# Mixer layer with gated delta rule, attention and layer-norm tail

A Trainium2 kernel in Tile, and a series of changes to it. Each change is traced through the code, then its result is given.

The kernel streams 714 weight chunks through `prep`, which loads `raw` by DMA, rounds it to `wh` on ScalarE and puts the remainder in `wl` on VectorE; each product is then three matmuls accumulated in PSUM and kept in program order. `wh`, `wl` and `raw` have three slots each, and `free`, `used` and `ready` count which places may be refilled, with four more places taken from finished `xh`/`xl` tiles at the end. `mixer` runs 28 groups of 16 chunks on x, while generators in `fg` and `bg` (convolution, delta rule, attention) are paced by the `slot()` calls inside `mm`. Their outputs go to DRAM tiles `yd` or stay on chip, and `ysplit` reloads the DRAM ones as the left operand of the `w2` groups. `tail` adds the residual, applies the first norm, runs the `w3` groups with the embedding gate and finishes with the second norm and the stores.

## The inputs

The reference program's inputs, by name, type and shape:

~~~text
x: float32 [1, 256, 4096]
p: float32 [1, 1, 256, 256]
w_in: float32 [1, 4096, 14400]
conv_w: float32 [1, 5, 4096]
a_log: float32 [1, 2, 16]
dt_bias: float32 [1, 2, 16]
gdn_norm_w: float32 [1, 128]
w_out: float32 [1, 4096, 4096]
ln1_g: float32 [1, 4096]
ln1_b: float32 [1, 4096]
w_ple_gate: float32 [1, 4096, 4096]
w_ple_up: float32 [1, 256, 4096]
ln2_g: float32 [1, 4096]
ln2_b: float32 [1, 4096]
~~~

## The kernel

This version passes the check below. Parts that the changes do not touch are left out, as marked.

~~~python
from contextlib import ExitStack
from functools import partial
import numpy as np
import concourse.bass as bass
import concourse.tile as tile
from concourse import mybir
F32 = mybir.dt.float32
F32R = mybir.dt.float32r
I32 = mybir.dt.int32
AF = mybir.ActivationFunctionType
ALU = mybir.AluOpType
AX = mybir.AxisListType
PSUM = bass.MemoryType.PSUM
P = 128
SEQ = 256
D = 4096
KT = D // P
NC = 512
KC = 2
NCH = KT // KC
NPAIR = 4
ALPHA = float(2.0 ** 0.25)
ISQ = float(128.0 ** -0.5)
L2_EPS = 1e-6
RMS_EPS = 1e-6
LN_EPS = 1e-5
PACE = 1.1
ZB = 1
def _const_layout():
    off, o = {}, 0
    for name, n in (
        ("ident", 128), ("m1", 256), ("m2", 256), ("lnc", 512), ("cos", 256), ("sin", 256),
        ("up32", 32), ("i32", 32), ("quad", 4), ("one", 2),
    ):
        off[name] = (o, n)
        o += n
    return off, o
COFF, CLEN = _const_layout()
def _constants():
# ... lines 40 to 59 left out
    c["one"] = np.ones((P, 2))
    return np.ascontiguousarray(np.concatenate([np.asarray(c[n], np.float32) for n in COFF], 1))
class Kernel:
    def __init__(self, tc, a, out):
        self.tc, self.nc, self.a, self.out = tc, tc.nc, a, out
        self.fg, self.bg = [], []
        self.free, self.used, self.ready = [None] * 3, [], []
    def mmul(self, out, **kw):
        self.tc.keep_in_program_order(self.nc.tensor.matmul(out, **kw))
    def trans(self, out, in_, ident):
        self.tc.keep_in_program_order(self.nc.tensor.transpose(out, in_, ident))
    def slot(self):
        for q in (self.fg, self.bg):
            if not q:
                continue
            q[0][1] -= 1
            while q and q[0][1] <= 0:
                try:
                    q[0][1] = next(q[0][0])
                except StopIteration:
                    q.pop(0)
            if self.fg:
                break
    def later(self, gen, q=None):
        (self.bg if q is None else q).append([gen, 1])
    def drain(self):
        while self.bg or self.fg:
            self.slot()
    def prep(self):
        self.free += self.used
        self.used.clear()
        if not self.wq:
            return
        place = self.free.pop(0)
        src, shape = self.wq.pop(0)
        nc = self.nc
        raw = self.wp.tile([P, KC * NC], F32, tag="raw", name="raw", bufs=3)
        nc.sync.dma_start(raw, src)
        if place is None:
            wh = self.wp.tile([P, KC * NC], F32R, tag="wh", name="wh", bufs=3)
            wl = self.wp.tile([P, KC * NC], F32R, tag="wl", name="wl", bufs=3)
        else:
            wh = self.xp.tile([P, KC * NC], F32R, tag=f"xh{place}", name="wh")
            wl = self.xp.tile([P, KC * NC], F32R, tag=f"xl{place}", name="wl")
        nc.scalar.copy(wh, raw)
        nc.vector.tensor_tensor(wl, raw, wh.bitcast(F32), op=ALU.subtract)
        m = shape[1]
        self.ready.append((place, [w.rearrange("p (k n) -> p k n", n=m) for w in (wh, wl)]))
    def chunk(self):
        self.fill()
        return self.take()
    def fill(self):
        while self.wq and self.free + self.used:
            self.prep()
    def take(self):
        place, w = self.ready.pop(0)
        self.used.append(place)
        return w
    def mm(self, accs, w, lhs, kts, first, last, ts=(0, 1), n=slice(0, NC)):
        wh, wl = w
        for j, kt in enumerate(kts):
            for t in ts:
                h, l = lhs(kt, t)
                s = first and j == 0
                e = last and j == len(kts) - 1
                self.mmul(accs[t][:, n], lhsT=h, rhs=wh[:, j, n], start=s, stop=False)
                self.mmul(accs[t][:, n], lhsT=h, rhs=wl[:, j, n], start=False, stop=False)
                self.mmul(accs[t][:, n], lhsT=l, rhs=wh[:, j, n], start=False, stop=e)
            self.slot()
    def group(self, lhs, accs=None, chunks=range(NCH), first=True, last=True, hook=None):
        accs = accs or self.accs()
        chunks = list(chunks)
        for c in chunks:
            self.mm(accs, self.chunk(), lhs, [2 * c, 2 * c + 1],
                    first and c == chunks[0], last and c == chunks[-1])
            if hook:
                hook(c)
        return accs
    def accs(self):
        return [self.pa.tile([P, NC], F32, tag="acc", name="acc") for _ in range(2)]
    def ps(self, *dims):
        t = self.pm.tile([P, NC], F32, tag="mx", name="mx")
        if len(dims) == 2:
            return t.rearrange("p (a b) -> p a b", b=dims[1])[:, :dims[0]]
        if len(dims) == 3:
            return t.rearrange("p (a b c) -> p a b c", b=dims[1], c=dims[2])[:, :dims[0]]
        return t
    def split(self, h, l, src):
        self.nc.scalar.copy(h, src)
        self.nc.vector.tensor_tensor(l, src, h.bitcast(F32), op=ALU.subtract)
    def rsqrt(self, x, n, pool, name="rs"):
        nc = self.nc
        tile = lambda k, dt=F32: pool.tile([P, n], dt, tag=name + k, name=name + k, bufs=2)
        hi, y0, t, t2, y1, r = tile("i", I32), tile("y", I32), tile("t"), tile("u"), tile("f"), tile("r")
        V = nc.vector
        V.tensor_scalar(hi, x.bitcast(I32), 1, None, op0=ALU.logical_shift_right)
        V.tensor_scalar(y0, hi, -1.0, float(0x5F3759DF), op0=ALU.mult, op1=ALU.add)
        y = y0.bitcast(F32)
        V.tensor_tensor(t, y, y, op=ALU.mult)
        V.scalar_tensor_tensor(t, t, -0.1875, x, op0=ALU.mult, op1=ALU.mult)
        V.scalar_tensor_tensor(y1, t, 0.5625, y, op0=ALU.add, op1=ALU.mult)
        V.tensor_tensor(t2, y1, y1, op=ALU.mult)
        V.scalar_tensor_tensor(t2, t2, 64.0 / 9, x, op0=ALU.mult, op1=ALU.mult)
        V.scalar_tensor_tensor(t, t2, -10.0 / 3, t2, op0=ALU.add, op1=ALU.mult)
        V.scalar_tensor_tensor(r, t, 5.0, y1, op0=ALU.add, op1=ALU.mult)
        return r
    def cst(self, name, *dims):
        o, n = COFF[name]
        t = self.consts[:, o:o + n]
        if len(dims) == 2:
            return t.rearrange("p (a b) -> p a b", b=dims[1])
        if len(dims) == 3:
            return t.rearrange("p (a b c) -> p a b c", b=dims[1], c=dims[2])
        return t
    def gates(self, acc):
        nc, cp, sp = self.nc, self.cp, self.mp
        tmp = sp.tile([P, 512], F32, tag="th", name="g_tmp", bufs=2)
        ab = tmp[:, 0:128].rearrange("p (a b) -> p a b", a=2)
        abT = sp.tile([64, SEQ], F32, tag="th", name="abT", bufs=2)
# ... lines 179 to 188 left out
        self.g = cp.tile([P, 2, 2, 16], F32, name="g")
        self.beta = cp.tile([P, 2, 2, 16], F32, name="beta")
        g2 = self.g.rearrange("p t d h -> p t (d h)")
        b2 = self.beta.rearrange("p t d h -> p t (d h)")
        V = nc.vector
# ... lines 194 to 214 left out
        self.gh = cp.tile([P, 2, 2, 16], F32R, name="gh")
        self.gl = cp.tile([P, 2, 2, 16], F32R, name="gl")
        self.split(self.gh, self.gl, self.g)
        self.m1r = cp.tile([P, 2, P], F32R, name="m1r")
# ... lines 219 to 226 left out
        self.E = cp.tile([P, 4, 16], F32, name="E")
        self.nEd = cp.tile([P, 2, 16], F32, name="nEd")
# ... lines 229 to 231 left out
    def conv_silu(self, nat, base, i, dst):
# ... lines 233 to 238 left out
        cv = mp.tile([P, 2, SEQ], F32, tag="cv", name="cv", bufs=1)
# ... lines 240 to 249 left out
        th = mp.tile([P, 2, SEQ], F32, tag="th", name="th", bufs=2)
# ... lines 251 to 253 left out
    def gdn_kq(self, st, p, nat):
        nc, mp = self.nc, self.mp
        st.kqT = mp.tile([P, 2, 2, SEQ], F32, tag="kqT", name="kqT", bufs=1)
        for kh in range(2):
            yield from self.conv_silu(nat, p * 8, 2 * kh, st.kqT[:, kh])
        sq = mp.tile([P, 8, P], F32, tag="Q", name="sq", bufs=2)
# ... lines 260 to 265 left out
        S = mp.tile([P, 8], F32, tag="st_S", name="st_S", bufs=2)
# ... lines 267 to 269 left out
        st.vsc = mp.tile([P, 2, 2, 2], F32, tag="st_v", name="st_v", bufs=2)
        nc.vector.scalar_tensor_tensor(st.vsc.rearrange("p a b c -> p (a b c)"), S, 0.5, rs, op0=ALU.mult, op1=ALU.mult)
        r2 = mp.tile([P, 2, 2, 2], F32, tag="st_r2", name="st_r2", bufs=2)
        nc.vector.tensor_tensor(r2.rearrange("p a b c -> p (a b c)"), rs, rs, op=ALU.mult)
        st.rq = mp.tile([P, 2, 2, 2], F32, tag="st_q", name="st_q", bufs=2)
        nc.vector.tensor_scalar(st.rq.rearrange("p a b c -> p (a b c)"), rs, ISQ, None, op0=ALU.mult)
        st.c = mp.tile([P, 2, 2, 4], F32, tag="st_c", name="st_c", bufs=2)
# ... lines 277 to 281 left out
        st.ce = mp.tile([P, 2, 4], F32, tag="st_ce", name="st_ce", bufs=2)
# ... lines 283 to 285 left out
    def gdn_v(self, st, p, nat):
        nc, mp = self.nc, self.mp
        ident = self.cst("ident")
        st.V = mp.tile([P, 2, 4, P], F32, tag="V", name="V", bufs=1)
        for kh in range(2):
            vT = mp.tile([P, 2, SEQ], F32, tag="kqm", name="vT", bufs=2)
# ... lines 292 to 299 left out
    def delta(self, st, p, os_):
        nc, mp = self.nc, self.mp
        m2 = self.cst("m2", 2, P)
        KH = range(2)
# ... lines 304 to 307 left out
        for kh in KH:
            kq = st.kqT[:, kh]
            kx = mp.tile([P, 6, P], F32, tag="kx", name="kx", bufs=2)
            kd.append(kx[:, 0:2])
            ko.append(kx[:, 2:6].rearrange("p (j a) c -> p j a c", a=2))
            kqm.append(mp.tile([P, 2, 2, P], F32, tag="kqm", name="kqm", bufs=2))
# ... lines 314 to 322 left out
        for kh in KH:
            for d in range(2):
                G = mp.tile([P, 2, 2, 2, P], F32R, tag=("X", "Y")[d], name="G", bufs=2)
                Gs.append(G)
                for k, gs in enumerate((self.gh, self.gl)):
                    for t in range(2):
                        for h in range(2):
                            nc.scalar.mul(G[:, k, t, h], m2[:, d], gs[:, t, d, hd[kh] + h:hd[kh] + h + 1].bitcast(F32))
                yield 2
        yield 1
        F, B, Q = [], [], []
        for kh in KH:
            fb = mp.tile([P, 2, 4, P], F32, tag="fb", name="fb", bufs=2)
            F.append(fb[:, 0])
            B.append(fb[:, 1])
            pf = self.ps(4, P)
            for d in range(2):
# ... lines 340 to 343 left out
            nc.vector.tensor_tensor(
                th(B[kh]), th(F[kh]), kd[kh].unsqueeze(2).to_broadcast([P, 2, 2, P]), op=ALU.mult)
            yield 1
        b32 = mp.tile([P, 2, 4, 32], F32, tag="b32", name="b32", bufs=1)
        bs = mp.tile([P, 2, 8, 32], F32, tag="bs", name="bs", bufs=1)
        z = mp.tile([P, 2, 8, 32], F32, tag="z", name="z", bufs=1)
        r = mp.tile([P, 2, 8, 32], F32, tag="r", name="r", bufs=1)
        cr = mp.tile([P, 2, 8, 32], F32, tag="cr", name="cr", bufs=1)
        for kh in KH:
# ... lines 353 to 355 left out
            for d in range(2):
                c = st.c[:, :, d, 2 * kh:2 * kh + 2].unsqueeze(3).to_broadcast([P, 2, 2, 32])
                nc.scalar.copy(th(cr[:, kh, 4 * d:4 * d + 4]), c)
        nc.vector.tensor_tensor(bs[:, :, 0:4], b32, cr[:, :, 0:4], op=ALU.mult)
        nc.vector.tensor_tensor(b32, b32, cr[:, :, 4:8], op=ALU.mult)
        for kh in KH:
            nc.vector.transpose(flat(bs[:, kh, 4:8]), flat(b32[:, kh]))
        all16 = lambda x: x.rearrange("p a b c -> p (a b) c")
        nc.vector.tensor_tensor(
            all16(bs), all16(bs), self.cst("up32").unsqueeze(1).to_broadcast([P, 16, 32]), op=ALU.mult)
        nc.vector.tensor_copy(all16(z), self.cst("i32").unsqueeze(1).to_broadcast([P, 16, 32]))
        yield 2
        zf, rf, bf = all16(z), all16(r), all16(bs)
        fill = []
        for kh in KH:
            Q.append(mp.tile([P, 2, 4, P], F32, tag="Q", name="Q", bufs=2))
            for d in range(2):
                fill.append((th(Q[kh][:, d]), th(F[kh]), kqm[kh][:, d].unsqueeze(2).to_broadcast([P, 2, 2, P])))
        due = 0.0
        for i in range(31, 0, -1):
            n = 32 - i
            nc.vector.stream_shuffle(rf[:, :, i:], zf[:, :, i:], mask=[i] * 32)
            if fill and n % 2:
                o_, a_, b_ = fill.pop()
                nc.vector.tensor_tensor(o_, a_, b_, op=ALU.mult)
                due += 0.6
            nc.vector.tensor_tensor(rf[:, :, i:], rf[:, :, i:], bf[:, :, i:i + 1].to_broadcast([P, 16, n]), op=ALU.mult)
            nc.vector.tensor_tensor(zf[:, :, i:], zf[:, :, i:], rf[:, :, i:], op=ALU.subtract)
            due += (0.5 + 0.07 * n) * PACE
            if due >= 1:
                yield int(due)
                due -= int(due)
        yield 1
        X = [mp.tile([P, 4, 2, P], F32, tag="X", name="X", bufs=2) for kh in KH]
        Y = [mp.tile([P, 4, 2, P], F32, tag="Y", name="Y", bufs=2) for kh in KH]
        quad = self.cst("quad").unsqueeze(1).unsqueeze(3).to_broadcast([P, 4, 4, 32])
        for kh in KH:
            nc.vector.transpose(flat(r[:, kh]), flat(z[:, kh]))
            nc.vector.tensor_tensor(bs[:, kh, 0:4], r[:, kh, 0:4], cr[:, kh, 0:4], op=ALU.mult)
            nc.vector.tensor_tensor(bs[:, kh, 4:8], z[:, kh, 4:8], cr[:, kh, 4:8], op=ALU.mult)
            for dst, parts in ((X[kh], (bs[:, kh, 0:4], bs[:, kh, 4:8])), (Y[kh], (r[:, kh, 4:8], z[:, kh, 0:4]))):
                for k, src in enumerate(parts):
                    nc.vector.tensor_tensor(
                        dst[:, :, k].rearrange("p n (q c) -> p n q c", c=32),
                        src.unsqueeze(2).to_broadcast([P, 4, 4, 32]), quad, op=ALU.mult)
                yield 2
        yield 1
        q4 = [slice(32 * q, 32 * q + 32) for q in range(4)]
        def runs(x, i):
            v = x[:, i]
            return bass.AP(tensor=v.tensor, offset=v.offset, ap=[list(v.ap[0]), [64, 2], [160, 2], [1, 32]])
        halves = lambda x, i: x[:, i].rearrange("p d (a c) -> p (d a) c", a=2)[:, 0:4:3]
        sub = lambda x, n: x.rearrange("p (a b c) -> p a b c", b=2, c=32) if n == 32 else x.rearrange("p (a c) -> p a c", a=2)
        for n, pick in ((32, runs), (64, halves)):
            S = []
            for kh in KH:
# ... lines 412 to 414 left out
                S.append(mp.tile([P, 4, P], F32, tag="S", name="S", bufs=2))
# ... lines 416 to 418 left out
            for kh in KH:
# ... lines 420 to 422 left out
                if n == 32:
# ... lines 424 to 428 left out
                    for k, rq, cq in ((1, 0, 1), (1, 2, 3), (0, 1, 0), (0, 3, 2)):
                        nc.scalar.mul(Y[kh][q4[rq], :, k, q4[cq]], pt[q4[rq], :, q4[cq]], -1.0)
                else:
                    nc.scalar.mul(Y[kh][0:64, :, 1, 64:128], pt[0:64, :, 64:128], -1.0)
                    nc.scalar.mul(Y[kh][64:128, :, 0, 0:64], pt[64:128, :, 0:64], -1.0)
# ... lines 434 to 437 left out
        DH = [(d, h) for d in range(2) for h in range(2)]
        wa, us = [], []
        for kh in KH:
# ... lines 441 to 443 left out
            wu = mp.tile([P, 2, 2, 2, P], F32, tag="X", name="wu", bufs=2)
# ... lines 445 to 453 left out
        for kh in KH:
# ... lines 455 to 459 left out
            vb.append(mp.tile([P, 2, 2, P], F32, tag="S", name="vb", bufs=2))
# ... lines 461 to 468 left out
        for kh in KH:
# ... lines 470 to 472 left out
            wb.append(mp.tile([P, 2, 2, P], F32, tag="kqm", name="wb", bufs=2))
# ... lines 474 to 485 left out
    def gdn_rest(self, st, p):
        nc, mp = self.nc, self.mp
        ident = self.cst("ident")
        ms = mp.tile([P, 2, 2, 2], F32, tag="ms", name="ms", bufs=2)
        os_ = [mp.tile([P, 2, 2, P], F32, tag=f"o{kh}", name="o", bufs=1) for kh in range(2)]
        yield from self.delta(st, p, os_)
        for kh in range(2):
            sq = mp.tile([P, P], F32, tag="sqo", name="sqo", bufs=2)
# ... lines 494 to 497 left out
        t1 = mp.tile([P, 2, 2, 2], F32, tag="f_t", name="f_t", bufs=1)
        f = mp.tile([P, 2, 2, 2], F32, tag="f_f", name="f_f", bufs=1)
# ... lines 500 to 508 left out
        yt = mp.tile([P, 4, SEQ], F32, tag="yt", name="yt", bufs=1)
# ... lines 510 to 527 left out
    def keep(self, i, yt):
        if i % 4 < 3:
            self.nc.sync.dma_start(self.yd[i], yt.rearrange("p a b -> p (a b)"))
        else:
            self.ylast[i] = yt
    def zgate(self, accs, zs):
        nc = self.nc
        for t in range(2):
            th = self.mp.tile([P, 2 * SEQ], F32, tag="th", name="thz", bufs=2)
            nc.scalar.activation(th, accs[t], AF.Tanh, scale=0.5)
            nc.vector.scalar_tensor_tensor(zs[:, t], th, 1.0, accs[t], op0=ALU.add, op1=ALU.mult)
            yield 1
    def rope(self, accs, dst):
        nc = self.nc
        cos, sin = self.cst("cos", 2, P), self.cst("sin", 2, 2, 64)
        for t in range(2):
            x = accs[t].rearrange("p (h d) -> p h d", d=P)
            d = dst[:, t].rearrange("p (h d) -> p h d", d=P)
            tmp = self.mp.tile([P, 4, P], F32, tag="th", name="rtmp", bufs=2)
# ... lines 547 to 553 left out
    def att_T(self, st, nat, name, scale):
        nc = self.nc
        ident = self.cst("ident")
        dst = self.mp.tile([P, 4, SEQ], F32, tag="fb", name=name + "T", bufs=2)
# ... lines 558 to 566 left out
    def att_scores(self, st):
# ... lines 568 to 571 left out
        st.den = mp.tile([P, 4, 2], F32, tag="den", name="den", bufs=2)
        def scores(h):
            ps = self.ps(2, SEQ)
            for t in range(2):
                self.mmul(ps[:, t], lhsT=st.q[:, h, t * P:(t + 1) * P], rhs=st.k[:, h], start=True, stop=True)
            sm = mp.tile([P, 2, SEQ], F32, tag="S", name="sm", bufs=2)
            nm = mp.tile([P, 2], F32, tag="nm", name="nm", bufs=2)
            nc.vector.tensor_tensor(sm, ps, lnc, op=ALU.add)
            nc.vector.tensor_reduce(nm, sm, axis=AX.X, op=ALU.max, negate=True)
            for t in range(2):
                nc.scalar.activation(sm[:, t], sm[:, t], AF.Exp, bias=nm[:, t:t + 1], accum_out=st.den[:, h, t:t + 1])
            return sm
        sms = []
        for h in range(5):
# ... lines 586 to 588 left out
            if h:
# ... lines 590 to 593 left out
                if h % 2:
                    pp = mp.tile([P, 2, 2, SEQ], F32, tag="X", name="pT", bufs=2)
# ... lines 596 to 598 left out
    def att_av(self, st, b):
# ... lines 600 to 602 left out
        rd = mp.tile([P, 4, 2], F32, tag="rd", name="rd", bufs=2)
        nc.vector.reciprocal(rd, st.den)
        yt = mp.tile([P, 4, SEQ], F32, tag="nat", name="yt", bufs=2)
        for hp in range(2):
# ... lines 607 to 614 left out
            yn = mp.tile([P, 2, 2, P], F32, tag="kqm", name="yn", bufs=2)
# ... lines 616 to 628 left out
    def build(self):
        nc, tc, a = self.nc, self.tc, self.a
        with ExitStack() as ctx:
            self.cp = ctx.enter_context(tc.tile_pool(name="cp", bufs=1))
            self.xp = ctx.enter_context(tc.tile_pool(name="xp", bufs=1))
            dp = ctx.enter_context(tc.tile_pool(name="dp", bufs=1, space=bass.MemoryType.DRAM))
            self.yd = {i: dp.tile([P, 4 * SEQ], F32, name=f"yd{i}") for i in (0, 1, 2, 4, 5, 6)}
            self.ylast = {}
            self.wp = ctx.enter_context(tc.tile_pool(name="wp", bufs=1))
            self.pa = ctx.enter_context(tc.tile_pool(name="pa", bufs=4, space=PSUM))
            self.pm = ctx.enter_context(tc.tile_pool(name="pm", bufs=4, space=PSUM))
            with tc.tile_pool(name="mp", bufs=1) as self.mp:
                self.mixer()
            with tc.tile_pool(name="lp", bufs=1) as self.lp:
                self.tail()
    def xtiles(self):
        h, l = {}, {}
        def new(i):
            h[i] = self.xp.tile([P, 4, SEQ], F32R, tag=f"xh{i}", name=f"xh{i}")
            l[i] = self.xp.tile([P, 4, SEQ], F32R, tag=f"xl{i}", name=f"xl{i}")
        lhs = lambda kt, t: (h[kt // 4][:, kt % 4, t * P:(t + 1) * P], l[kt // 4][:, kt % 4, t * P:(t + 1) * P])
        return h, l, lhs, new
    def mixer(self):
        nc, a = self.nc, self.a
        big = lambda name, g, cs=range(NCH): [(a[name][g, c], (KC, NC)) for c in cs]
        self.wq = big("w1", 0) + [(a["wab"][i], (16, 64)) for i in range(2)]
        for g in range(1, 28):
            self.wq += big("w1", g)
        parts = ([0, 1, 2, 3, 4, 5, 8, 9, 10, 11, 12, 13], [6, 7, 14, 15])
        for cs in parts:
            for g in range(2):
                self.wq += big("w2", g, cs)
        for g in range(2, 8):
            self.wq += big("w2", g)
        self.wq += [(a["wup"][g], (KC, NC)) for g in range(4)]
        for g in range(8):
            ws = big("w3", g)
            if 1 <= g < 5:
                ws.insert(3, (a["wup"][3 + g], (KC, NC)))
            self.wq += ws
        xh, xl, lhs, new = self.xtiles()
        accs = self.accs()
        self.consts = self.cp.tile([P, CLEN], F32, name="consts")
        self.convw = self.cp.tile([P, 32, 5], F32, name="convw")
        self.normw = self.cp.tile([P, 1], F32, name="normw")
        self.lnT = self.cp.tile([P, 2, KT], F32, name="lnT")
        def load_x(i):
            raw = self.mp.tile([P, 2, SEQ], F32, tag="nat", name="xraw", bufs=2)
            nc.sync.dma_start(raw, a["xT"][i])
            if i % 2 == 0:
                new(i // 2)
            r = slice(2 * (i % 2), 2 * (i % 2) + 2)
            self.split(xh[i // 2][:, r], xl[i // 2][:, r], raw)
        for i in range(NCH):
            load_x(i)
            self.prep()
            if i:
                self.mm(accs, self.take(), lhs, [2 * i - 2, 2 * i - 1], i == 1, False)
            if i == 8:
                nc.sync.dma_start(self.consts, a["consts"])
                nc.sync.dma_start(self.convw, a["convw"])
                nc.sync.dma_start(self.normw, a["normw"])
                nc.sync.dma_start(self.lnT, a["lnT"])
        self.mm(accs, self.chunk(), lhs, [2 * NCH - 2, 2 * NCH - 1], False, True)
        yh, yl, self.lhs_y, newy = self.xtiles()
        def ysplit(c):
            if c % 2 == 0 and c // 2 - 1 in (0, 1, 2, 4, 5, 6):
                i = c // 2 - 1
                raw = self.wp.tile([P, 4, SEQ], F32, tag="raw", name="yraw", bufs=3)
                nc.sync.dma_start(raw.rearrange("p a b -> p (a b)"), self.yd[i])
                newy(i)
                self.split(yh[i], yl[i], raw)
        class St:
            pass
        for b in range(4):
            st, sa = St(), St()
            for part in range(7):
                if b or part:
                    accs = self.group(lhs, hook=ysplit if (b, part) == (3, 6) else None)
                if part < 2:
                    nat = self.mp.tile([P, 2, NC], F32, tag="nat", name="nat", bufs=2)
                    for t in range(2):
                        nc.scalar.copy(nat[:, t], accs[t])
                    if b == 0 and part == 0:
                        gacc = self.ps()[0:64, 0:SEQ]
                        for c in range(2):
                            wh, wl = self.chunk()
                            for j in range(16):
                                kt = 16 * c + j
                                h, l = xh[kt // 4][:, kt % 4], xl[kt // 4][:, kt % 4]
                                for k, (w, x) in enumerate(((wh, h), (wl, h), (wh, l))):
                                    self.mmul(gacc, lhsT=w[:, j], rhs=x, start=kt + k == 0, stop=kt + k == KT + 1)
                        self.later(self.gates(gacc))
# ... lines 722 to 724 left out
                elif part < 4:
                    nat = self.mp.tile([P, 2, NC], F32, tag="nat", name="nat", bufs=2)
                    self.later(self.rope(accs, nat), self.fg)
                    self.later(self.att_T(sa, nat, "qk"[part - 2], ISQ if part == 2 else 1.0))
                elif part == 4:
                    sa.v = self.mp.tile([P, 2, NC], F32, tag="va", name="va", bufs=1)
# ... lines 731 to 733 left out
                else:
                    zs = self.mp.tile([P, 2, NC], F32, tag="zs", name="zs", bufs=ZB)
# ... lines 736 to 745 left out
    def tail(self):
        nc, a, lp = self.nc, self.a, self.lp
        ident = self.cst("ident")
        y = lp.tile([P, 2, 8, NC], F32, name="y")
        pT = lp.tile([P, 2, SEQ], F32, name="pT_")
        ph = lp.tile([P, 2, SEQ], F32R, name="ph")
        pl = lp.tile([P, 2, SEQ], F32R, name="pl")
        nc.sync.dma_start(pT, a["pT"])
        self.split(ph, pl, pT)
        st1, st2 = ([lp.tile([P, 8, 6], F32, name=f"st{i}_{t}") for t in range(2)] for i in range(2))
        lhs_p = lambda kt, t: (ph[:, kt, t * P:(t + 1) * P], pl[:, kt, t * P:(t + 1) * P])
        ple = []
        def embed():
            g = len(ple)
            accs = [self.ps(), self.ps()]
            self.mm(accs, self.chunk(), lhs_p, [0, 1], True, True)
            pe = lp.tile([P, 2, NC], F32, tag=f"ple{g % 4}", name="ple")
            for t in range(2):
                nc.scalar.mul(pe[:, t], accs[t], 0.5)
            ple.append(pe)
        rows = lp.tile([5, 8, NC], F32R, name="rows")
        sel = lp.tile([5, 2], F32, name="sel")
        nc.sync.dma_start(sel, a["sel"])
        n5 = lp.tile([P, 2, 5], F32R, name="n5")
        for t in range(2):
            nc.scalar.copy(n5[:, t, 3:5], self.cst("one"))
        def mk_rows(g):
            r5 = lp.tile([5, NC], F32, tag="xs", name="r5", bufs=5)
            nc.sync.dma_start(r5, a["rows"][:, g * NC:(g + 1) * NC])
            rh = lp.tile([5, NC], F32R, tag="rh", name="rh", bufs=1)
            rl = lp.tile([5, NC], F32, tag="rl", name="rl", bufs=1)
            nc.scalar.copy(rh, r5)
            nc.vector.tensor_tensor(rl, r5, rh.bitcast(F32), op=ALU.subtract)
            nc.scalar.mul(r5, rh.bitcast(F32), sel[:, 1:2])
            nc.vector.scalar_tensor_tensor(rows[:, g], rl, sel[:, 0:1], r5, op0=ALU.mult, op1=ALU.add)
        todo = []
        def hook(c):
            if todo:
                todo.pop(0)()
        rest = range(NCH - 3, NCH)
        for g in range(8):
            xs = []
            for t in range(2):
                x = lp.tile([P, NC], F32, tag="xs", name="xs", bufs=5)
                nc.sync.dma_start(x, a["x"][t * P:(t + 1) * P, g * NC:(g + 1) * NC])
                xs.append(x)
            def fin(t, g=g, xs=xs, accs=None):
                nc.vector.scalar_tensor_tensor(y[:, t, g], xs[t], ALPHA, accs[t], op0=ALU.mult, op1=ALU.add)
                nc.vector.bn_stats(st1[t][:, g], y[:, t, g])
            if g < 7:
                if g < 2:
                    accs = self.group(self.lhs_y, self.oacc[g], [6, 7, 14, 15], False, True, hook=hook)
                else:
                    accs = self.group(self.lhs_y, hook=hook)
                todo += [partial(fin, t, accs=accs) for t in range(2)]
                continue
            accs = self.group(self.lhs_y, None, range(NCH - 3), True, False, hook=hook)
            self.fill()
            ws = [self.take() for _ in rest]
            norms = []
            for t in range(2):
                for w, c in zip(ws, rest):
                    self.mm(accs, w, self.lhs_y, [2 * c, 2 * c + 1], False, c == NCH - 1, ts=(t,))
                    if t:
                        self.prep()
                fin(t, accs=accs)
                norms.append(self.ln_stats(st1[t], f"l1{t}"))
        hh, hl, lhs, newh = self.xtiles()
        for i in range(8):
            newh(i)
        def norm(g, ts=(0, 1)):
            for t in ts:
                rstd, nmr = norms[t]
                nc.scalar.activation(y[:, t, g], y[:, t, g], AF.Identity, scale=rstd, bias=nmr)
        def norm_T(g):
            for k2 in range(2):
# ... lines 822 to 825 left out
                        self.trans(ps[:, c, t * P:(t + 1) * P], y[:, t, g, j * P:(j + 1) * P], ident)
                for c in range(2):
                    j = 2 * k2 + c
                    kt = 4 * g + j
                    gs, bs = self.lnT[:, 0, kt:kt + 1], self.lnT[:, 1, kt:kt + 1]
                    ht = lp.tile([P, NC], F32, tag="th2", name="ht", bufs=4)[:, 0:SEQ]
                    nc.vector.tensor_scalar(ht, ps[:, c], gs, bs, op0=ALU.mult, op1=ALU.add)
                    self.split(hh[g][:, j], hl[g][:, j], ht)
        norm(0)
        embed()
        embed()
        embed()
        norm_T(0)
# ... lines 839 to 842 left out
        R = 7
        for g in range(8):
            gb = []
            for i in range(3):
                r = lp.tile([P, NC], F32, tag="xs", name=f"gb{i}", bufs=5)
                nc.sync.dma_start(r, a["lnr"][i:i + 1, g * NC:(g + 1) * NC].to_broadcast([P, NC]))
                gb.append(r)
            def resid(t, g=g, gb=gb):
                nc.gpsimd.tensor_tensor(y[:, t, g], y[:, t, g], gb[0], op=ALU.mult)
                nc.gpsimd.tensor_tensor(y[:, t, g], y[:, t, g], gb[1], op=ALU.add)
            def fin(t, n=slice(0, NC), st=None, g=g, accs=None):
                th = lp.tile([P, NC], F32, tag="th2", name="th2", bufs=4)[:, n]
                yy = y[:, t, g, n]
                nc.scalar.activation(th, accs[t][:, n], AF.Tanh, scale=0.5)
                nc.vector.scalar_tensor_tensor(th, th, 1.0, ple[g][:, t, n], op0=ALU.add, op1=ALU.mult)
                nc.vector.scalar_tensor_tensor(yy, yy, ALPHA, th, op0=ALU.mult, op1=ALU.add)
                nc.vector.bn_stats(st2[t][:, g] if st is None else st, yy)
            def zmul(t, g=g, r=gb[2], e=nc.vector):
                e.tensor_tensor(y[:, t, g], y[:, t, g], r, op=ALU.mult)
# ... lines 862 to 865 left out
            if g < 7:
                for c in range(NCH):
                    if g == 0 and c % 2 == 0 and 2 + c // 2 < 8:
                        norm_T(2 + c // 2)
                        if 3 + c // 2 < 8:
                            norm(3 + c // 2)
                    self.mm(accs, self.chunk(), lhs, [2 * c, 2 * c + 1], c == 0, c == NCH - 1)
                    hook(c)
                for t in range(2):
# ... lines 875 to 877 left out
                if g < 4:
                    todo.append(embed)
                todo += [partial(mk_rows, g), partial(zmul, 0), partial(zmul, 1)]
        halves = [slice(i * SEQ, (i + 1) * SEQ) for i in range(2)]
        acc1 = [accs[1], self.accs()[0]]
        todo.append(partial(mk_rows, 7))
        for c in range(NCH - R):
            w = self.chunk()
            self.mm(accs, w, lhs, [2 * c, 2 * c + 1], c == 0, False, ts=(0,))
            for i in range(2):
                self.mm([None, acc1[i]], w, lhs, [2 * c, 2 * c + 1], c == 0, False, ts=(1,), n=halves[i])
            hook(c)
            if c % 2 and c // 2 < R - 3:
                self.free.append(c // 2)
        self.fill()
        rest = range(NCH - R, NCH)
        ws = [self.take() for _ in rest]
        for w, c in zip(ws, rest):
            self.mm(accs, w, lhs, [2 * c, 2 * c + 1], False, c == NCH - 1, ts=(0,))
        fin(0, accs=accs)
        st7 = lp.tile([P, 9, 6], F32, name="st7")
        nc.vector.tensor_copy(st7[:, 0:7], st2[1][:, 0:7])
        lt = [None, None]
        def rows_T(t):
            ps = self.ps()[0:5, 0:P]
            self.trans(ps, n5[:, t].bitcast(F32), ident)
            lt[t] = lp.tile([5, P], F32R, name=f"lt{t}")
            nc.scalar.copy(lt[t], ps)
        def out(t, g):
            q = self.ps()
            self.mmul(q, lhsT=lt[t], rhs=rows[:, g], start=True, stop=True)
            nc.vector.scalar_tensor_tensor(y[:, t, g], y[:, t, g], rs[t], q, op0=ALU.mult, op1=ALU.add)
            nc.sync.dma_start(self.out[t * P:(t + 1) * P, g * NC:(g + 1) * NC], y[:, t, g])
        rs = [self.ln_stats(st2[0], "l20", n5[:, 0])[0], None]
        zmul(0, e=nc.gpsimd)
        for i in range(2):
            n = halves[i]
            accs[1] = acc1[i]
            for w, c in zip(ws, rest):
                if i and c == NCH - 4:
                    rows_T(0)
                if i and c >= NCH - 3:
                    out(0, 2 * (c - NCH + 3))
                    out(0, 2 * (c - NCH + 3) + 1)
                self.mm(accs, w, lhs, [2 * c, 2 * c + 1], False, c == NCH - 1, ts=(1,), n=n)
            fin(1, n, st7[:, 7 + i], accs=accs)
        rs[1] = self.ln_stats(st7, "l21", n5[:, 1])[0]
# ... lines 925 to 930 left out
    def ln_stats(self, st, name, n5=None):
        nc, lp = self.nc, self.lp
        V = nc.vector
        mv = lp.tile([P, 2], F32, name=name + "m")
        V.bn_aggr(mv, st)
        x = lp.tile([P, 1], F32, name=name + "v")
        V.tensor_scalar(x, mv[:, 1:2], LN_EPS, None, op0=ALU.add)
        rs = self.rsqrt(x, 1, lp, name)
        nmr = lp.tile([P, 1], F32, name=name + "n")
        V.scalar_tensor_tensor(nmr, mv[:, 0:1], -1.0, rs, op0=ALU.mult, op1=ALU.mult)
        if n5 is not None:
            m2, r2 = mv[:, 0:1].to_broadcast([P, 2]), rs.to_broadcast([P, 2])
            V.scalar_tensor_tensor(n5[:, 0:3:2], m2, -1.0, r2, op0=ALU.mult, op1=ALU.mult)
            V.tensor_tensor(n5[:, 1:2], nmr, n5[:, 0:1].bitcast(F32), op=ALU.subtract)
        return rs, nmr
def _tiles(w):
    n = w.shape[1]
    k = w.shape[0] // (KC * P)
    return w.reshape(k, KC, P, n).transpose(0, 2, 1, 3).reshape(k, P, KC * n)
def _arrays(inp):
# ... lines 951 to 954 left out
    Z = slice
# ... lines 956 to 992 left out
def kernel(**inputs):
# ... lines 994 to 997 left out
    aps = {
        n: nc.dram_tensor("in_" + n, v.shape, mybir.dt.from_np(v.dtype), kind="ExternalInput").ap()
        for n, v in arrays.items()
    }
    out = nc.dram_tensor("out_y", (SEQ, D), F32, kind="ExternalOutput").ap()
# ... lines 1003 to 1007 left out
~~~

## The check

Each version is built for the chip and then run in the instruction-level simulator with its race detector on. The run must end, and the outputs must be finite and agree with the reference within bounds. A version can fail by a data race (a PSUM bank conflict among them), a semaphore race, a deadlock, NaN or inf, wrong values, a read of memory that it has not written, or a refusal by the build. The simulator fills memory that was never written with NaN and refuses most reads of bytes that still belong to an earlier tile. Tile gives a tile its slot at its first write; tiles of one tag take their slots in the order in which the code first writes them, while other ready work may be reordered; a deadlock over slots is found when the kernel is built.

## Change 1, to the kernel above

This one passes the check and is taken as given; some later changes start from it.

~~~diff
--- before.py
+++ after.py
@@ -24,7 +24,8 @@
 L2_EPS = 1e-6
 RMS_EPS = 1e-6
 LN_EPS = 1e-5
-PACE = 1.1
+PACE = 1.25
+LAG = 2
 ZB = 1
 def _const_layout():
     off, o = {}, 0
@@ -806,8 +807,6 @@
             for t in range(2):
                 for w, c in zip(ws, rest):
                     self.mm(accs, w, self.lhs_y, [2 * c, 2 * c + 1], False, c == NCH - 1, ts=(t,))
-                    if t:
-                        self.prep()
                 fin(t, accs=accs)
                 norms.append(self.ln_stats(st1[t], f"l1{t}"))
         hh, hl, lhs, newh = self.xtiles()
@@ -829,7 +828,10 @@
                     kt = 4 * g + j
                     gs, bs = self.lnT[:, 0, kt:kt + 1], self.lnT[:, 1, kt:kt + 1]
                     ht = lp.tile([P, NC], F32, tag="th2", name="ht", bufs=4)[:, 0:SEQ]
-                    nc.vector.tensor_scalar(ht, ps[:, c], gs, bs, op0=ALU.mult, op1=ALU.add)
+                    if j == 3:
+                        nc.scalar.activation(ht, ps[:, c], AF.Identity, scale=gs, bias=bs)
+                    else:
+                        nc.vector.tensor_scalar(ht, ps[:, c], gs, bs, op0=ALU.mult, op1=ALU.add)
                     self.split(hh[g][:, j], hl[g][:, j], ht)
         norm(0)
         embed()
~~~

## Change 2, to the kernel above

~~~diff
--- before.py
+++ after.py
@@ -85,12 +85,9 @@
     def drain(self):
         while self.bg or self.fg:
             self.slot()
-    def prep(self):
-        self.free += self.used
-        self.used.clear()
+    def prep(self, place=None):
         if not self.wq:
             return
-        place = self.free.pop(0)
         src, shape = self.wq.pop(0)
         nc = self.nc
         raw = self.wp.tile([P, KC * NC], F32, tag="raw", name="raw", bufs=3)
~~~

The change gives `prep` a `place` argument defaulting to `None` and removes the lines that recycle `used` and pop from `free`. Two things are to be checked: whether the loop in `fill` stops before more chunks are outstanding than the three slots of `wh` and `wl` can hold, and whether places added by `self.free.append(c // 2)` still reach `prep`.

`fill` loops `while self.wq and self.free + self.used`, and nothing now pops `free`, so it stays at three `None` entries and only an empty `wq` ends the loop. After the 16 preps of the opening loop, the first `chunk()` therefore preps the other 698 of 714 entries. Entries 0 to 449 (`w1`, `wab`) need only x, so their matmuls run in order and release slots.

Entries 450, 451 and 452, the first of `w2`, then fill the three `wh` slots. Their matmuls read `self.lhs_y`, whose `yh[0]` is split from `yraw`, a tile of tag `raw` that the code writes after every weight's `raw`. Entry 453's copy waits for a `wh` slot, so `raw` of 453, 454 and 455 hold all three `raw` slots and 456 waits. `yraw` stands behind it, `yh[0]` is never written, and 450 never releases `wh`: the circle is closed.

`self.prep()` passes no place, so values from `self.free.append(c // 2)` are never used. The seven chunks of the last `ws` would share three slots, a second circle, but they stand behind 453 in the same tag.

Verdict: it deadlocks.

Result: the version deadlocked.

~~~text
DeadlockException: Deadlock detected!
Tile wh_3071 (needed by I-3073, InstTensorCopy from kernel.py::101) is waiting for a slot of tag 'wh' (without tag= or offset=, a tile's tag is its name) of pool 'wp' (bufs=3); all of that tag's slots are held by wh_3053, wh_3059, wh_3065.
Tile raw_3087 (needed by I-3088, InstDMACopy from kernel.py::94) is waiting for a slot of tag 'raw' (without tag= or offset=, a tile's tag is its name) of pool 'wp' (bufs=3); all of that tag's slots are held by raw_3069, raw_3075, raw_3081.
If the tiles on a line above must be live at the same time, raise bufs= for their tag or give some of them another tag.
  line 1000, in kernel: with tile.TileContext(nc) as tc:
~~~

## Change 3, on top of change 1

~~~diff
--- before.py
+++ after.py
@@ -64,6 +64,7 @@
     def __init__(self, tc, a, out):
         self.tc, self.nc, self.a, self.out = tc, tc.nc, a, out
         self.fg, self.bg = [], []
+        self.wls = []
         self.free, self.used, self.ready = [None] * 3, [], []
     def mmul(self, out, **kw):
         self.tc.keep_in_program_order(self.nc.tensor.matmul(out, **kw))
@@ -103,7 +104,7 @@
             wh = self.xp.tile([P, KC * NC], F32R, tag=f"xh{place}", name="wh")
             wl = self.xp.tile([P, KC * NC], F32R, tag=f"xl{place}", name="wl")
         nc.scalar.copy(wh, raw)
-        nc.vector.tensor_tensor(wl, raw, wh.bitcast(F32), op=ALU.subtract)
+        self.wls.append(nc.vector.tensor_tensor(wl, raw, wh.bitcast(F32), op=ALU.subtract).ins)
         m = shape[1]
         self.ready.append((place, [w.rearrange("p (k n) -> p k n", n=m) for w in (wh, wl)]))
     def chunk(self):
@@ -375,13 +376,15 @@
         due = 0.0
         for i in range(31, 0, -1):
             n = 32 - i
-            nc.vector.stream_shuffle(rf[:, :, i:], zf[:, :, i:], mask=[i] * 32)
-            if fill and n % 2:
-                o_, a_, b_ = fill.pop()
-                nc.vector.tensor_tensor(o_, a_, b_, op=ALU.mult)
-                due += 0.6
-            nc.vector.tensor_tensor(rf[:, :, i:], rf[:, :, i:], bf[:, :, i:i + 1].to_broadcast([P, 16, n]), op=ALU.mult)
-            nc.vector.tensor_tensor(zf[:, :, i:], zf[:, :, i:], rf[:, :, i:], op=ALU.subtract)
+            with self.tc.issue_after(self.wls[-LAG]):
+                nc.vector.stream_shuffle(rf[:, :, i:], zf[:, :, i:], mask=[i] * 32)
+                if fill and n % 2:
+                    o_, a_, b_ = fill.pop()
+                    nc.vector.tensor_tensor(o_, a_, b_, op=ALU.mult)
+                    due += 0.6
+                nc.vector.tensor_tensor(
+                    rf[:, :, i:], rf[:, :, i:], bf[:, :, i:i + 1].to_broadcast([P, 16, n]), op=ALU.mult)
+                nc.vector.tensor_tensor(zf[:, :, i:], zf[:, :, i:], rf[:, :, i:], op=ALU.subtract)
             due += (0.5 + 0.07 * n) * PACE
             if due >= 1:
                 yield int(due)
@@ -651,6 +654,7 @@
         return h, l, lhs, new
     def mixer(self):
         nc, a = self.nc, self.a
+        self.ready = []
         big = lambda name, g, cs=range(NCH): [(a[name][g, c], (KC, NC)) for c in cs]
         self.wq = big("w1", 0) + [(a["wab"][i], (16, 64)) for i in range(2)]
         for g in range(1, 28):
~~~

The change records each `wl` subtract in `self.wls`, issues the substitution loop of `delta` behind the entry `LAG` from the end, and rebinds `self.ready` in `mixer`. Two things are to be checked: whether the subtract named by `self.wls[-LAG]` can always run without waiting on the instructions queued behind it, and whether `self.ready` holds no chunk when `mixer` rebinds it.

`chunk` refills before it takes, so while `mm` works on chunk c, `ready` holds c+1 and c+2. `delta` advances from `self.slot()` inside that `mm`; there `self.wls[-1]` is the subtract of c+2 and `self.wls[-LAG]` that of c+1. With three slots per tag, the `wh` and `wl` of c+1 follow those of c−2, whose matmuls are already emitted. Its `raw` slot is released by a copy and a subtract that are also already emitted; where `ysplit` puts `yraw` in that tag, its `split` is emitted in the same call.

Everything the subtract waits for thus stands earlier in the code than the shuffles and multiplies of the `with` block. The added edge runs from an earlier VectorE instruction to later ones, so no circle forms.

`__init__` makes `self.ready` an empty list. `prep` is the only appender and before it appends it tests `self.wq`, which `mixer` first assigns below the new line. No chunk can have been queued, so the rebinding swaps one empty list for another and loses nothing.

Verdict: it passes the check.

Result: the version passed the check.

## Change 4, to the kernel above

~~~diff
--- before.py
+++ after.py
@@ -806,8 +806,6 @@
             for t in range(2):
                 for w, c in zip(ws, rest):
                     self.mm(accs, w, self.lhs_y, [2 * c, 2 * c + 1], False, c == NCH - 1, ts=(t,))
-                    if t:
-                        self.prep()
                 fin(t, accs=accs)
                 norms.append(self.ln_stats(st1[t], f"l1{t}"))
         hh, hl, lhs, newh = self.xtiles()
~~~

The change removes the `prep` calls made during the second row-half's pass over `ws` in the eighth group of `tail`. Two things are to be checked: whether `fill`, reached through `chunk` in `embed`, finds the places of `ws` in `used` and reloads them after their last matmuls, and whether `ready` still delivers the `wup` and `w3` chunks in the order their consumers take them.

The `fill()` before `ws` brings `ready` to chunks 13, 14 and 15, and three takes leave `ready` and `free` empty and `used` holding three `None` places. The two passes over `t` emit every matmul of these chunks, in program order through `mmul`. `embed` then calls `chunk`, so `fill` sees a non-empty `used`; its first `prep` moves the three places to `free` and the loop preps three times. The slots of the new `wh` and `wl` tiles wait for the 36 matmuls on `ws`, all earlier in the code, so each slot is released.

`prep` pops the front of `wq` and appends to `ready`; `take` pops the front of `ready`. The k-th take therefore gets the k-th queued entry whatever the moment of its prep, and the removed lines contained no take. The first `embed()` preps `wup` 0 to 2 and takes 0. The second preps `wup` 3 and takes 1. The third preps the first `w3` chunk and takes 2. The later `wup` entries keep index 3 of their `w3` lists, so every consumer gets its own chunk.

Verdict: it passes the check.

Result: the version passed the check.

## Change 5, to the kernel above

~~~diff
--- before.py
+++ after.py
@@ -63,7 +63,7 @@
     def __init__(self, tc, a, out):
         self.tc, self.nc, self.a, self.out = tc, tc.nc, a, out
         self.fg, self.bg = [], []
-        self.free, self.used, self.ready = [None] * 3, [], []
+        self.depth = 3
     def mmul(self, out, **kw):
         self.tc.keep_in_program_order(self.nc.tensor.matmul(out, **kw))
     def trans(self, out, in_, ident):
@@ -85,12 +85,9 @@
     def drain(self):
         while self.bg or self.fg:
             self.slot()
-    def prep(self):
-        self.free += self.used
-        self.used.clear()
+    def prep(self, place=None):
         if not self.wq:
             return
-        place = self.free.pop(0)
         src, shape = self.wq.pop(0)
         nc = self.nc
         raw = self.wp.tile([P, KC * NC], F32, tag="raw", name="raw", bufs=3)
@@ -104,17 +101,11 @@
         nc.scalar.copy(wh, raw)
         nc.vector.tensor_tensor(wl, raw, wh.bitcast(F32), op=ALU.subtract)
         m = shape[1]
-        self.ready.append((place, [w.rearrange("p (k n) -> p k n", n=m) for w in (wh, wl)]))
+        self.ready.append((wh.rearrange("p (k n) -> p k n", n=m), wl.rearrange("p (k n) -> p k n", n=m)))
     def chunk(self):
-        self.fill()
-        return self.take()
-    def fill(self):
-        while self.wq and self.free + self.used:
+        while len(self.ready) < self.depth and self.wq:
             self.prep()
-    def take(self):
-        place, w = self.ready.pop(0)
-        self.used.append(place)
-        return w
+        return self.ready.pop(0)
     def mm(self, accs, w, lhs, kts, first, last, ts=(0, 1), n=slice(0, NC)):
         wh, wl = w
         for j, kt in enumerate(kts):
@@ -650,6 +641,7 @@
         return h, l, lhs, new
     def mixer(self):
         nc, a = self.nc, self.a
+        self.ready = []
         big = lambda name, g, cs=range(NCH): [(a[name][g, c], (KC, NC)) for c in cs]
         self.wq = big("w1", 0) + [(a["wab"][i], (16, 64)) for i in range(2)]
         for g in range(1, 28):
@@ -662,10 +654,9 @@
             self.wq += big("w2", g)
         self.wq += [(a["wup"][g], (KC, NC)) for g in range(4)]
         for g in range(8):
-            ws = big("w3", g)
-            if 1 <= g < 5:
-                ws.insert(3, (a["wup"][3 + g], (KC, NC)))
-            self.wq += ws
+            self.wq += big("w3", g)
+            if g < 4:
+                self.wq.append((a["wup"][4 + g], (KC, NC)))
         xh, xl, lhs, new = self.xtiles()
         accs = self.accs()
         self.consts = self.cp.tile([P, CLEN], F32, name="consts")
@@ -683,7 +674,7 @@
             load_x(i)
             self.prep()
             if i:
-                self.mm(accs, self.take(), lhs, [2 * i - 2, 2 * i - 1], i == 1, False)
+                self.mm(accs, self.ready.pop(0), lhs, [2 * i - 2, 2 * i - 1], i == 1, False)
             if i == 8:
                 nc.sync.dma_start(self.consts, a["consts"])
                 nc.sync.dma_start(self.convw, a["convw"])
@@ -800,8 +791,9 @@
                 todo += [partial(fin, t, accs=accs) for t in range(2)]
                 continue
             accs = self.group(self.lhs_y, None, range(NCH - 3), True, False, hook=hook)
-            self.fill()
-            ws = [self.take() for _ in rest]
+            while len(self.ready) < 3:
+                self.prep()
+            ws = [self.ready.pop(0) for _ in rest]
             norms = []
             for t in range(2):
                 for w, c in zip(ws, rest):
@@ -888,10 +880,12 @@
                 self.mm([None, acc1[i]], w, lhs, [2 * c, 2 * c + 1], c == 0, False, ts=(1,), n=halves[i])
             hook(c)
             if c % 2 and c // 2 < R - 3:
-                self.free.append(c // 2)
-        self.fill()
+                self.prep(c // 2)
+                self.depth += 1
+        while self.wq:
+            self.prep()
         rest = range(NCH - R, NCH)
-        ws = [self.take() for _ in rest]
+        ws = [self.ready.pop(0) for _ in rest]
         for w, c in zip(ws, rest):
             self.mm(accs, w, lhs, [2 * c, 2 * c + 1], False, c == NCH - 1, ts=(0,))
         fin(0, accs=accs)
~~~

The change replaces the `free` and `used` bookkeeping with a `depth` count, passes places to `prep` directly, and moves the later `wup` chunks in `wq`. Two things are to be checked: whether the seven chunks of the last `ws` fit together in the slots of `wh`, `wl` and the unconsumed `xh{place}`, `xl{place}` tiles, and whether each `embed` pops a `wup` chunk from `ready`.

Each `chunk()` fills `ready` to `depth` and pops one, so the last group opens with its chunks 0 and 1 ready and `depth` 3. Its loop takes chunks 0 to 8. The calls `self.prep(c // 2)` at c = 1, 3, 5, 7 put chunks 4, 7, 10 and 13 at places 0 to 3, and every other chunk goes to `wh`. Chunks 4 and 7 are consumed inside the loop and their places are not used again. `ws` is chunks 9 to 15: two sit at places 2 and 3, and 9, 11, 12, 14, 15 need five `wh` slots of three.

Chunks 9, 11 and 12 hold the slots until their `ts=(1,)` matmuls for both halves. Those follow the whole `ts=(0,)` pass in program order, and that pass includes chunk 14's matmuls. These wait for 14's copy into `wh`, which waits for a slot: a closed circle.

`embed` enters `todo` after a group, and `hook(c)` follows `mm`. The appended `wup` chunk is therefore popped by the next group's c = 0 matmuls, giving wrong values, but the slot deadlock is found at build, before any value exists.

Verdict: it deadlocks.

Result: the version deadlocked.

~~~text
DeadlockException: Deadlock detected!
Tile wh_16862 (needed by I-16864, InstTensorCopy from kernel.py::101) is waiting for a slot of tag 'wh' (without tag= or offset=, a tile's tag is its name) of pool 'wp' (bufs=3); all of that tag's slots are held by wh_16770, wh_16808, wh_16832.
If the tiles on a line above must be live at the same time, raise bufs= for their tag or give some of them another tag.
  line 997, in kernel: with tile.TileContext(nc) as tc:
~~~

## Change 6, on top of change 1

~~~diff
--- before.py
+++ after.py
@@ -24,8 +24,7 @@
 L2_EPS = 1e-6
 RMS_EPS = 1e-6
 LN_EPS = 1e-5
-PACE = 1.25
-LAG = 2
+PACE = 1.1
 ZB = 1
 def _const_layout():
     off, o = {}, 0
@@ -807,6 +806,8 @@
             for t in range(2):
                 for w, c in zip(ws, rest):
                     self.mm(accs, w, self.lhs_y, [2 * c, 2 * c + 1], False, c == NCH - 1, ts=(t,))
+                    if t:
+                        self.prep()
                 fin(t, accs=accs)
                 norms.append(self.ln_stats(st1[t], f"l1{t}"))
         hh, hl, lhs, newh = self.xtiles()
~~~

The change sets `PACE` back to 1.1, deletes `LAG`, and restores the `prep` calls in the second row-half's pass of `tail`, keeping the ScalarE form of `ht`. Two things are to be checked: whether each restored `prep` takes a `wh` and `wl` slot whose chunk in `ws` has no matmul still to come, and whether no remaining line reads `LAG`.

`ws` holds chunks 13, 14 and 15, which fill the three `wh` and `wl` slots, and `used` has three `None` places. At t = 0 no prep runs, and all three chunks keep their slots for the second pass, whose matmuls still read them. At t = 1 each `self.prep()` follows the `mm` of one chunk with `ts=(t,)`, its last use. The first call moves three places into `free` and pops one; its new tiles need the slot of chunk 13, whose 12 matmuls are all emitted by then. The second and third calls meet 14 and 15 in the same state. Afterwards `free` and `used` are empty, so the first `embed` preps nothing and takes the first `wup` chunk from `ready`.

`LAG` came into the version it starts from as a lone assignment beside `PACE`; that diff added no expression using it. The kernel above runs to its end without the name being defined, so none of its executed lines looks it up. Deleting the assignment leaves no unresolved name, and `PACE`, which `delta` does read, is still assigned.

Verdict: it passes the check.

Result: the version passed the check.
